# A change to a kernel

A Trainium2 kernel in raw Bass. Each change is traced through the code before it is run; then its result is given, and at the end why.

## The inputs

From the reference program:

~~~python
D_MODEL = 1024
BATCH = 1
SEQ = 256
DEPTH = 2
GRID_W = 64
HEAD_DIM = 128
ATTN_WIDTH = D_MODEL
N_HEADS = ATTN_WIDTH // HEAD_DIM
N_KV_HEADS = 2
GROUP = N_HEADS // N_KV_HEADS
KV_WIDTH = N_KV_HEADS * HEAD_DIM
Q_BLOCK = 128
ROPE_THETA = 10000.0
ROPE_HALF = HEAD_DIM // 2
POOL_WINDOWS = (2, 4, 8, 16)
N_POOL_GROUPS = 4
POOL_WIDTH = D_MODEL // 2
POOL_GROUP_DIM = POOL_WIDTH // N_POOL_GROUPS
IN_COLS = ATTN_WIDTH + 2 * KV_WIDTH + POOL_WIDTH + 2 * D_MODEL
N_PEER_HEADS = 8
PEER_QUERY_DIM = 512
SUBKEY_DIM = PEER_QUERY_DIM // 2
N_KEYS = 128
N_EXPERTS = N_KEYS * N_KEYS
PEER_TOPK = 16
TOKEN_BLOCK = 128
N_ADA = 6
EPS = 1e-6
DEPTH_2 = 4
N_MIXERS = 3
HEAD_DIM_2 = 64
ROT_DIM = HEAD_DIM_2 // 4
ROPE_THETA_2 = 500000.0
NORM_EPS = 1e-6
D_FF = 4 * D_MODEL
DIFF_HEADS = D_MODEL // (2 * HEAD_DIM_2)
DIFF_QK_WIDTH = DIFF_HEADS * 2 * HEAD_DIM_2
DIFF_V_DIM = 2 * HEAD_DIM_2
DIFF_IN = 2 * DIFF_QK_WIDTH + DIFF_HEADS * DIFF_V_DIM
DENSE_Q_BLOCK = 128
MOBA_TOPK = 3
def setup_inputs(seed=0):
    out = dict(first_inputs(seed))
    for name, value in second_inputs(seed + 1).items():
        if name != "x":
            out[name + "_2"] = value
    return out
def setup_inputs(seed=0):
    import zlib
    import numpy as np
    out = dict(_drawn_inputs(seed))
    spreads = {}
    factors = {'q_norm_w': 8.0,
     'k_norm_w': 8.0,
     'pool_scale': 2.972,
     'mlp_norm_g_2': 3.204,
     'diff_lam_q2_2': 4.059,
     'diff_subln_g_2': 3.852,
     'swa_b_in_2': 25.668,
     'swa_sinks_2': 18.377,
     'final_norm_g_2': 7.86}
    for name, (base, spread) in spreads.items():
        noise = np.random.default_rng([zlib.crc32(name.encode()), seed]).standard_normal(out[name].shape)
        drawn = base * np.exp(spread * noise) if base else spread * noise
        out[name] = __import__('jax').numpy.asarray(drawn.astype(out[name].dtype))
    for name, factor in factors.items():
        out[name] = (out[name] * factor).astype(out[name].dtype)
    return out
~~~

## The kernel

This version passes the check below. Parts that the changes do not touch are left out, as marked.

~~~python
from contextlib import ExitStack
import concourse.bass as bass
import numpy as np
from concourse import mybir
F32 = mybir.dt.float32
F32R = mybir.dt.float32r
I32 = mybir.dt.int32
U32 = mybir.dt.uint32
ALU = mybir.AluOpType
ACT = mybir.ActivationFunctionType
AX = mybir.AxisListType.X
P = 128
D = 1024
S = 256
NT = S // P
KC = D // P
UC = 512
RING = 4
RING2 = 2
NPC = 4
# ... lines 21 to 23 left out
HD1 = 128
# ... lines 25 to 27 left out
NKEY = 128
NEXP = NKEY * NKEY
TOPK = 16
GB = 8
# ... lines 32 to 45 left out
COFF = {}
CW = 0
# ... lines 48 to 50 left out
CRES = COFF["m8"][0]
def const_table():
    t = np.zeros((P, CW), np.float32)
    def put(name, a):
        lo, hi = COFF[name]
# ... lines 56 to 69 left out
    for w in POOL_WINDOWS:
        lo = np.clip(tok - w // 2, 0, S)
# ... lines 72 to 108 left out
class Counts:
    def __init__(self, ring=RING):
        self.ring = ring
        self.unit = 0
# ... lines 113 to 119 left out
        self.out = 0
        self.slot = [0] * ring
    def next_slot(self):
        s = self.unit % self.ring
# ... lines 124 to 132 stand in the diff
        "expert_u", "expert_v", "final_norm_w"]
INS2 = ["positions_2", "attn_norm_g_2", "mlp_norm_g_2", "diff_w_in_2", "diff_w_out_2",
        "diff_lam_q1_2", "diff_lam_k1_2", "diff_lam_q2_2", "diff_lam_k2_2", "diff_subln_g_2",
        "moba_w_in_2", "moba_w_out_2", "swa_w_in_2", "swa_b_in_2", "swa_sinks_2", "swa_w_out_2",
        "mlp_w_up_2", "mlp_w_down_2", "final_norm_g_2"]
def program(nc, T, out):
    with ExitStack() as ctx:
        def sb(name, shape, dt=F32):
            return ctx.enter_context(nc.sbuf_tensor(name, shape, dt))
        def sem(name):
            return ctx.enter_context(nc.semaphore(name))
        ctx.enter_context(nc.allow_non_contiguous_dma(reason="small parameter vectors"))
        const = sb("const", [P, CRES])
        def cst(name):
            lo, hi = COFF[name]
            return const[:, lo:hi]
# ... lines 149 to 155 left out
        proj = sb("proj", [P, NT, 4096])
        ring_at = nc.sbuf_base
        ring = sb("ring", [P, RING, KC, UC])
        vbuf_at = nc.sbuf_base
        vbuf = sb("vbuf", [P, GB, D])
        rowb = sb("rowb", [P, 2, D])
        prow = sb("prow", [P, P])
        pcol = sb("pcol", [P, P])
        modc = sb("modc", [P, 48])
        cact = sb("cact", [P, KC])
        aff = sb("aff", [P, 4, KC])
        wrow = sb("wrow", [P, 4, P])
# ... lines 168 to 193 left out
        lin = ctx.enter_context(nc.psum_tensor("lin", [P, 4, 512], F32))
        psT = ctx.enter_context(nc.psum_tensor("psT", [P, 2, 512], F32))
        psS = ctx.enter_context(nc.psum_tensor("psS", [P, 2, 512], F32))
# ... lines 197 to 211 left out
        ring3 = ring[:, 3, :, :].rearrange("p k n -> p (k n)")
        ring2 = ring[:, 2, 2:8, :].rearrange("p k n -> p (k n)")
        pr1 = pr[:, :, :, :].rearrange("p a b s -> p (a b s)")
        def vrow(i):
            if i < 8:
                return vbuf[:, i, :]
            if i < 12:
                return ring3[:, (i - 8) * D:(i - 7) * D]
            return ring2[:, (i - 12) * D:(i - 11) * D] if i < 15 else pr1
        def idx_at(cb):
            return psS[:, 0, 32 * (cb % 2):32 * (cb % 2) + TOPK]
        def w_at(cb):
# ... lines 224 to 229 stand in the diff
        def split_tensor(name, shape, at):
            return nc.alloc_sbuf_tensor_at(name, shape, F32R, offset=at)
        ws = split_tensor("weights_split", [P, NPC, 2, D], ring_at + 2 * 4 * KC * UC)
        xh = split_tensor("xT_high", [P, KC, S], xT_at)
        xl = split_tensor("xT_low", [P, KC, S], vbuf_at + 2 * 4 * D)
        a_s = split_tensor("act_split", [P, 2, 2, 4 * S], proj_at)
        def rl(b):
            return proj[:, 1, b * 1024:(b + 1) * 1024]
        def raw_piece(slot, p, kind, w):
            if kind == "block":
                return ring[:, slot, :, p * P:(p + 1) * P]
            return ring[:, slot, :, :].rearrange("p k n -> p (k n)")[:, p * w:(p + 1) * w]
        def part(p, which, kind, w):
# ... lines 243 to 248 stand in the diff
        x_ready = sem("x_ready")
        n_sq = sem("norm_squares")
        n_rec = sem("norm_reciprocal")
        n_rstd = sem("norm_rstd")
        xn_ready = sem("xn_ready")
        tr_done = sem("transposed")
        tr_used = sem("transposes_copied")
        lin_done = sem("linear_done")
        lin_used = sem("linear_copied")
        p_tr = sem("params_transposed")
        p_col = sem("params_in_columns")
        s_cact = sem("c_activated")
        s_ada = sem("ada_done")
        acc_ready = sem("ada_partial_sums_ready")
# ... lines 263 to 278 left out
        sk_ld = [sem(f"sub_keys_loaded{i}") for i in range(2)]
# ... lines 280 to 313 left out
        achain = sem("act_step")
        pchain = sem("pool_step")
        s_out = sem("output_stored")
# ... lines 317 to 324 stand in the diff
                   idx_ready, u_free, v_free, h_ready, gate_ready, gelu_ready,
                   s_m8, ri_ready, it_done, it_used, rw_ready, wt_done, wst_ready,
                   rl_done, a_done, dchain, achain]]
# ... lines 328 to 331 left out
        def layer_end(eng, l):
            eng.sem_inc(arrive, 1)
            wait_loop(eng, go, l + 1)
# ... lines 335 to 353 stand in the diff
                sp.dma_start(prow[0:48, :], T["ada_b"][l].rearrange("(r j) -> r j", j=P)).then_inc(s_par, 16)
                sp.dma_start(prow[48:56, :], T["norm_mix_w"][l].rearrange("(r j) -> r j", j=P)).then_inc(s_par, 16)
# ... lines 356 to 370 stand in the diff
                for n in range(2):
                    unit(C, cols_of(T["w_attn_o"][l], n * UC, UC), (lin_done, n + 9))
                for n in range(2):
                    unit(C, cols_of(T["w_out"][l], n * UC, UC), (lin_done, n + 13))
                def head_loads(h, j, first):
                    if first:
                        sp.wait_ge(lin_done, 9 + j)
                    else:
                        wait_loop(sp, q_done, h - 1)
                    sp.dma_start(ring[:, j, :, :], cols_of(T["w_query"][l], h * UC, UC)
                                 if isinstance(h, int) else
                                 T["w_query"][l].rearrange("(k p) (h n) -> h p k n", p=P, n=UC)[h]).then_inc(ld[j], 16)
                    if first:
                        sp.wait_ge(lin_done, 13)
# ... lines 385 to 394 stand in the diff
                sp.wait_ge(x_ready, 2)
                wait_loop(sp, arrive, 4 * l + 4, alone=True)
                for group in cleared:
                    for s in group:
                        sp.sem_clear(s)
                sp.sem_inc(go, 1)
            C = Counts(RING2)
            sp.dma_start(rowb[:, 0, :], T["final_norm_w"].rearrange("(a d) -> a d", a=1).to_broadcast([P, D])).then_inc(s_par, 16)
            sp.dma_start(rowb[:, 1, :], T["final_norm_g_2"].rearrange("(a d) -> a d", a=1).to_broadcast([P, D])).then_inc(s_par, 16)
            sp.dma_start(prow[0:32, :], T["attn_norm_g_2"].rearrange("l (r j) -> (l r) j", j=P)).then_inc(s_par, 16)
            sp.dma_start(prow[32:64, :], T["mlp_norm_g_2"].rearrange("l (r j) -> (l r) j", j=P)).then_inc(s_par, 16)
            sp.dma_start(posi[:, :], T["positions_2"].rearrange("a (t p) -> p (a t)", p=P)).then_inc(s_par, 16)
            sp.dma_start(wrow[:, 0:2, :], T["diff_subln_g_2"].rearrange("(a l) d -> a l d", a=1).to_broadcast([P, 2, P])).then_inc(s_par, 16)
            sp.dma_start(sinks[:, :], T["swa_sinks_2"].to_broadcast([P, 16])).then_inc(s_par, 16)
            sp.dma_start(bias_row[:, 0:SWA_IN], T["swa_b_in_2"].to_broadcast([P, SWA_IN])).then_inc(s_par, 16)
            for i, m in enumerate(MIXERS2):
                slot = i // 3
                if m is DIFF:
                    if slot:
                        sp.wait_ge(lam_x, 1)
                    for v, name in enumerate(("q1", "k1", "q2", "k2")):
                        sp.dma_start(lamv[:, v, :], T[f"diff_lam_{name}_2"][slot:slot + 1, :].to_broadcast([P, HD2])).then_inc(lam_e, 16)
# ... lines 417 to 419 left out
                def unit2(src, kc=KC, cols=UC):
                    slot, _ = C.next_slot()
                    if C.unit > RING2:
                        sp.wait_ge(lo_ready, NPC * (C.unit - RING2))
                    dst = ring[:, slot, :, :].rearrange("p k n -> p (k n)")[:, 0:kc * cols]
                    sp.dma_start(dst.rearrange("p (k n) -> p k n", k=kc), src).then_inc(ld[slot], 16)
# ... lines 426 to 434 left out
                with sp.Fori(0, 3) as r:
                    for k, src in enumerate((down[2 * r], up[2 * r + 2], down[2 * r + 1], up[2 * r + 3])):
# ... lines 437 to 439 left out
                        sp.dma_start(dst.rearrange("p (k n) -> p k n", k=KC if k % 2 else 4), src).then_inc(ld[at], 16)
# ... lines 441 to 444 left out
            sp.wait_ge(xn_ready, 2)
# ... lines 446 to 448 left out
        def _(pe):
            def tr_group(C, srcs):
                if C.tr >= 2:
                    pe.wait_ge(tr_used, C.tr - 1)
                for n, src in enumerate(srcs):
                    mm = pe.transpose(psT[:, C.tr % 2, n * P:(n + 1) * P], src, ident)
                mm.then_inc(tr_done, 1)
# ... lines 456 to 459 left out
            def norm(C):
                C.norm += 1
                C.xn += 2
                pe.wait_ge(xn_ready, C.xn)
                tr_all(C, xn)
            def linear(C, lhs, kc, rhs, cols):
                pair = 2 * (C.lin % 2)
                if C.lin >= 2:
                    pe.wait_ge(lin_used, C.lin - 1)
                for t in range(NT):
                    for k in range(kc):
                        mm = pe.matmul(lin[:, pair + t, 0:cols], lhs[:, k, t * P:(t + 1) * P], rhs[:, k, :],
                                       start=(k == 0), stop=(k == kc - 1))
                C.lin += 1
                return mm.then_inc(lin_done, 1)
            def linear_units(C, lhs, n, cols=UC):
                for _ in range(n):
                    slot, landed = C.next_slot()
                    pe.wait_ge(ld[slot], landed)
                    w = ring[:, slot, :, :].rearrange("p k n -> p (k n)")[:, 0:KC * cols].rearrange("p (k n) -> p k n", k=KC)
                    linear(C, lhs, KC, w, cols)
            def attention(C, m):
                pe.wait_ge(lin_used, C.lin)
                tr0 = C.tr
                if C.tr:
                    pe.wait_ge(tr_used, C.tr)
# ... lines 486 to 494 left out
                pe.wait_ge(tr_used, C.tr)
                for i in range(m.nsub + 4):
                    if i < m.nsub:
                        g = C.sc + i
                        qb, kb, lo, hi = m.score_operands(i)
                        if g >= 2:
                            pe.wait_ge(sc_used, g - 1)
                        for t in range(NT):
                            n = m.keys(t)
                            mm = pe.matmul(psS[:, g % 2, t * S:t * S + n], qkT[lo:hi, qb, t * P:(t + 1) * P],
                                           qkT[lo:hi, kb, 0:n], start=True, stop=True)
                        mm.then_inc(sc_done, 1)
                    o = m.head_at(i, 2)
                    if o is not None:
# ... lines 509 to 512 left out
                        for n, (kt, t) in enumerate(m.blocks()):
                            mm = pe.transpose(psT[:, g % 2, n * P:(n + 1) * P],
                                              pr[:, g % 2, t, kt * P:(kt + 1) * P], ident)
                        mm.then_inc(pt_done, 1)
# ... lines 517 to 521 left out
            def values(C, m, o):
# ... lines 523 to 528 left out
                for t in range(NT):
                    mine = [(n, kt) for n, (kt, tt) in enumerate(m.blocks()) if tt == t]
                    for n, kt in mine:
                        mm = pe.matmul(lin[:, g % 2, t * m.width:(t + 1) * m.width],
# ... lines 533 to 540 stand in the diff
                    mm = pe.matmul(row[n], ones, acc, start=True, stop=True)
                else:
                    for j in range(4):
                        mm = pe.matmul(psS[:, 0, 4 * n + j:4 * n + j + 1], acc[:, j * P:(j + 1) * P], ones[:, 0:1],
# ... lines 545 to 558 stand in the diff
                for n in range(8):
                    slot, landed = UNIT_AT["in", n]
                    pe.wait_ge(ld[slot], landed)
                    linear(C, xT, KC, ring[:, slot, :, :], UC)
                    for a in {0: [4], 1: [5], 2: [6], 6: [7], 7: [8, 9]}.get(n, []):
                        ada_sum(a)
# ... lines 565 to 568 left out
                for g in range(NPG):
                    for kt in range(NT):
                        lo = COFF["pool"][0] + (g * NT + kt) * S
                        mm = pe.matmul(psS[:, g // 2, (g % 2) * S:(g % 2 + 1) * S],
                                       proj[:, kt, 1536 + g * P:1536 + (g + 1) * P], const[:, lo:lo + S],
                                       start=(kt == 0), stop=(kt == NT - 1))
# ... lines 575 to 580 stand in the diff
                mm.then_inc(pl_mm, 1)
                ada_sum(11)
                pe.wait_ge(tok_ready, 1)
                tr_all(C, tokb)
                pe.wait_ge(tr_used, C.tr)
                for n in range(2):
                    slot, landed = C.next_slot()
# ... lines 588 to 596 stand in the diff
                for n in range(2):
# ... lines 598 to 603 stand in the diff
                def query(h, j, first):
                    wait_loop(pe, sk_ld[j], 16 if isinstance(h, int) and h < 2 else (h - j) * 8 + 16)
                    if not (isinstance(h, int) and h == 0):
                        wait_loop(pe, ps_used, h)
                        wait_loop(pe, q_used, h)
                        wait_loop(pe, sk_used, h)
                    for q in range(2):
                        for c in range(2):
                            mm = pe.transpose(psT[:, 0, (2 * q + c) * NKEY:(2 * q + c + 1) * NKEY],
                                              skn[:, j, q, c * P:(c + 1) * P], ident)
                    mm.then_inc(sk_done, 1)
                    wait_loop(pe, ld[j], (h - j) * 8 + 16 * (qbase + 1))
                    for b in (2, 3, 0, 1):
                        if b == 0:
                            wait_loop(pe, sk_used, h + 1)
                        for k in range(KC):
                            mm = pe.matmul(psT[:, b // 2, (b % 2) * S:(b % 2 + 1) * S], ring[:, j, k, b * P:(b + 1) * P],
                                           xT[:, k, :], start=(k == 0), stop=(k == KC - 1))
                    mm.then_inc(q_done, 1)
                    wait_loop(pe, q_used, h + 1)
                    for t in range(NT):
                        for q in range(2):
                            for c in range(2):
                                mm = pe.matmul(psS[:, 1, (2 * t + q) * NKEY:(2 * t + q + 1) * NKEY],
                                               qTx[:, 2 * q + c, t * P:(t + 1) * P], skT[:, 2 * q + c, :],
                                               start=(c == 0), stop=(c == 1))
                    mm.then_inc(ps_done, 1)
                def indices_by_pair(c, cb):
# ... lines 632 to 634 left out
                    pe.matmul(idx_at(cb), rep_i[:, cb % 2, :], cst("g16"), start=True, stop=True,
                              skip_group_check=True).then_inc(it_done, 1)
                def weights_by_pair(h, j, t, ahead=True):
# ... lines 638 to 642 left out
                    pe.matmul(w_at(cb), rep_w, cst("g16"), start=True, stop=True, skip_group_check=True).then_inc(wt_done, 1)
                def expert_sum(h, j, t, ahead=True):
# ... lines 645 to 647 left out
                    for s in range(NSET):
# ... lines 649 to 651 left out
                        for half in range(2):
                            for b in range(4):
                                mm = pe.matmul(lin[32 * b:32 * b + 32, 2 * half + t, :], wst[:, cb % 2, 4 * b + s, :],
                                               vrow(SETROWS * s + b)[:, half * 512:(half + 1) * 512], start=False, stop=False,
                                               skip_group_check=True)
                        mm.then_inc(v_free, 1)
# ... lines 658 to 661 left out
                pe.wait_ge(tr_used, C.tr)
                pe.wait_ge(lin_used, C.lin)
                for b in range(4):
                    mm = pe.matmul(lin[:, b, :], ident, cst("zero"), start=True, stop=False, skip_group_check=True)
# ... lines 666 to 680 left out
                for b in range(4):
                    mm = pe.matmul(lin[:, b, :], ident, cst("zero"), start=False, stop=True, skip_group_check=True)
                mm.then_inc(lin_done, 2)
# ... lines 684 to 693 left out
            def linear2(cols):
# ... lines 695 to 697 left out
                for p in range(NPC):
                    pe.wait_ge(lo_ready, NPC * C.unit + p + 1)
                    for t in range(NT):
                        for kk in range(2):
# ... lines 702 to 704 left out
                            mm = three(lin[:, pair + t, 0:cols], (xh[:, k, tok], xl[:, k, tok]), w,
# ... lines 706 to 716 left out
            for i, m in enumerate(MIXERS2):
# ... lines 718 to 737 left out
                def up(n, b, q0):
                    if not (isinstance(n, int) and n + ub < 2):
                        wait_loop(pe, rl_done, n + (ub - 1))
                    for p in range(NPC):
                        wait_loop(pe, lo_ready, q0 + (p + 1))
                        for k in range(KC):
                            w = [ws[:, p, q, k * P:(k + 1) * P] for q in range(2)]
                            mm = three((psT, psS)[b][:, p // 2, (p % 2) * S:(p % 2 + 1) * S], w,
                                       (xh[:, k, :], xl[:, k, :]), k == 0, k == KC - 1)
                        mm.then_inc(pc_used, 1)
                def down(n, b, q0):
                    wait_loop(pe, a_done, n + (ub + 1))
                    for p in range(NPC):
                        wait_loop(pe, lo_ready, q0 + (p + 1))
                        for t in range(NT):
                            a = [a_s[:, b, q, p * S + t * P:p * S + (t + 1) * P] for q in range(2)]
                            for half in range(2):
                                w = [ws[:, p, q, half * 512:(half + 1) * 512] for q in range(2)]
                                mm = three(lin[:, 2 * half + t, :], a, w, False, False)
                        mm.then_inc(pc_used, 1)
                def last_down(n, b, q0):
                    pe.wait_ge(a_done, n + (ub + 1))
                    for half in range(2):
                        for p in range(NPC):
                            pe.wait_ge(lo_ready, q0 + (p + 1))
                            for t in range(NT):
                                a = [a_s[:, b, q, p * S + t * P:p * S + (t + 1) * P] for q in range(2)]
                                w = [ws[:, p, q, half * 512:(half + 1) * 512] for q in range(2)]
                                mm = three(lin[:, 2 * half + t, :], a, w, False, p == NPC - 1)
                            if half == 1:
                                mm.then_inc(pc_used, 1)
                        if half == 0:
                            mm.then_inc(lin_done, 1)
# ... lines 771 to 783 left out
        def _(act):
            chain = [0]
            def link(ins):
                chain[0] += 1
                ins.then_inc(achain, 1)
                act.wait_ge(achain, chain[0])
            def norm(C):
                if C.x:
                    act.wait_ge(x_ready, C.x)
                n = C.norm
                for t in range(NT):
                    if t:
                        act.wait_ge(n_sq, 2 * n + 1)
                    elif n:
                        act.wait_ge(n_rstd, n)
                    act.activation(tokb[:, 0, :], x[:, t, :], ACT.Square, accum_out=st[:, t:t + 1]).then_inc(n_sq, 1)
                act.wait_ge(n_rec, n + 1)
                act.activation(st[:, 4:6], st[:, 2:4], ACT.Sqrt).then_inc(n_rstd, 1)
                C.norm += 1
                C.xn += 2
            def attention(C, m):
                for i in range(m.nsub + 2):
# ... lines 806 to 813 left out
                    if i < m.nsub:
# ... lines 815 to 832 left out
                        if m is SWA:
                            a = act.activation(st[:, 20 + 2 * (g % 2):22 + 2 * (g % 2)], st[:, 12 + 2 * (g % 2):14 + 2 * (g % 2)],
                                               ACT.Exp, bias=sinks[:, i:i + 1])
# ... lines 836 to 847 stand in the diff
                    pair = 2 * (C.lin % 2)
                    a = act.activation(proj[:, :, n * UC:(n + 1) * UC], lin[:, pair:pair + 2, :],
                                       ACT.Copy if n < 4 else ACT.Sigmoid)
                    a.then_inc(lin_used, 1)
# ... lines 852 to 855 left out
                attention(C, GQA)
                act.wait_ge(pl_mm, 1)
                act.wait_ge(pv_done, C.out)
# ... lines 859 to 864 stand in the diff
                C.x += 1
                act.wait_ge(tr_used, 4 + 5 + 4)
                norm(C)
# ... lines 868 to 900 left out
            def row_squares(C):
                act.wait_ge(x_ready, C.x)
                n = C.norm
                for t in range(NT):
                    if t:
                        act.wait_ge(n_sq, 2 * n + 1)
                    act.activation(tokb[:, 0, :], x[:, t, :], ACT.Square, accum_out=st[:, t:t + 1]).then_inc(n_sq, 1)
                C.norm += 1
            def row_rstd(C, i):
                act.wait_ge(n_rec, C.norm)
                act.activation(st[:, 4:6], st[:, 2:4], ACT.Sqrt).then_inc(n_rstd, 1)
                act.wait_ge(n_rstd, i + 2)
            def high_at(slot, landed, q0, kind, w, first=False):
                wait_loop(act, ld[slot], landed)
                for p in range(NPC):
                    if not first:
                        wait_loop(act, pc_used, q0 + (p + 1 - NPC))
                    act.activation(part(p, 0, kind, w), raw_piece(slot, p, kind, w), ACT.Copy).then_inc(hi_ready, 1)
# ... lines 919 to 922 left out
            def xT_high(C, gains):
                for k in range(0, KC, 2):
                    act.wait_ge(tr_done, C.tr + 1)
# ... lines 926 to 1001 left out
        def _(dve):
            chain = [0]
            def link(ins):
                chain[0] += 1
                ins.then_inc(dchain, 1)
                dve.wait_ge(dchain, chain[0])
# ... lines 1008 to 1010 left out
            def restart_chain():
                dve.sem_clear(dchain)
                chain[0] = 0
# ... lines 1014 to 1149 left out
            def probs(C, m, s):
# ... lines 1151 to 1159 left out
                for t in range(NT):
# ... lines 1161 to 1168 left out
                    else:
                        ins = dve.scalar_tensor_tensor(out=pr[:, o % 2, t, 0:n], in0=rope_t[:, 2 * (g % 2) + t, 0:n], scalar=rt,
                                                       in1=pr[:, o % 2, t, 0:n], op0=ALU.mult, op1=ALU.add)
# ... lines 1172 to 1175 left out
            def head_rms(src, heads, lo, ready):
                for t in range(NT):
                    for name, (a, n) in enumerate(heads):
                        sq = xn[:, t, 0:n * P]
                        link(dve.tensor_tensor(sq, src[:, t, a:a + n * P], src[:, t, a:a + n * P], ALU.mult))
                        link(dve.tensor_reduce(st[:, lo:lo + n], sq.rearrange("p (h d) -> p h d", d=P), AX, ALU.add))
                        lo += n
                r = st[:, 24:lo]
                link(dve.tensor_scalar(r, r, 1.0 / P, EPS, ALU.mult, ALU.add))
# ... lines 1185 to 1216 stand in the diff
                dve.wait_ge(p_tr, 1)
# ... lines 1218 to 1231 stand in the diff
                head_rms(proj, ((0, NQ1), (D, NKV1)), 24, 1)
                for t in range(NT):
                    for h in range(NQ1 + NKV1):
                        sl = proj[:, t, h * P:(h + 1) * P]
                        gain = wrow[:, 0 if h < NQ1 else 1, :]
# ... lines 1237 to 1240 left out
                    v = proj[:, t, 0:nh * P].rearrange("p (h r e f) -> p h r e f", r=2, e=2, f=32)
                    tmp = xn[:, :, :].rearrange("p t d -> p (t d)")
                    for r in range(2):
# ... lines 1244 to 1253 left out
                        link(dve.tensor_tensor(x2, tt[2], tt[3], ALU.add))
                for n in range(7, 10):
                    ada_unit(n)
# ... lines 1257 to 1259 left out
                dve.wait_ge(lin_used, C.lin)
# ... lines 1261 to 1263 left out
                for n in (10, 11):
                    ada_unit(n)
                for half in range(2):
# ... lines 1267 to 1272 stand in the diff
                    gc = (2048 if n < 2 else 3072) + (n % 2) * UC
                    for t in range(NT):
                        to = xn[:, t, cols] if n < 2 else tokb[:, t, cols]
                        link(dve.tensor_tensor(to, lin[:, pair + t, :], proj[:, t, gc:gc + UC], ALU.mult))
                    dve.sem_inc(lin_used, 1)
                    C.lin += 1
# ... lines 1279 to 1287 stand in the diff
                    link(dve.max_index(iu[:, 0:8], v[:, 0:8], src))
                    link(dve.match_replace(work, v[:, 0:8], src, -3e38))
                    link(dve.max(v[:, 8:16], work))
                    link(dve.max_index(iu[:, 8:16], v[:, 8:16], work))
                def topk(h, j, t):
                    cb = NT * j + t
                    restart_chain()
                    if t == 0:
                        wait_loop(dve, ps_done, h + 1)
                        link(dve.tensor_copy(topb[:, :, 0, :], psS[:, 1, :].rearrange("p (a n) -> p a n", n=NKEY)))
# ... lines 1298 to 1317 left out
                        link(dve.tensor_tensor(m(2 + q), down(posfl[:, q, :]), along(cst("iota")), ALU.is_equal))
# ... lines 1319 to 1335 left out
                def dots(h, j, t, ahead=True):
                    cb = NT * j + t
                    c = (h - j) * 2 + cb
                    for k in range(TOPK):
                        n = 16 * cb + k
                        wait_loop(dve, u_ld[n % GB], l * LANDED + (h - j) * 64 + 16 * (n // GB + 1))
                        dve.tensor_tensor_reduce(ubuf[:, n % GB, :], ubuf[:, n % GB, :], tokb[:, t, :], 1.0, 0.0,
                                                 ALU.mult, ALU.add, hdot[:, cb, k:k + 1]).then_inc(h_ready, 1)
# ... lines 1344 to 1585 left out
def kernel(**inputs):
# ... lines 1587 to 1590 left out
    for name in INS1 + INS2:
        a = np.ascontiguousarray(inputs[name])
        arrays[f"in_{name}"] = a
        tensors[name] = nc.dram_tensor(f"in_{name}", a.shape, mybir.dt.from_np(a.dtype), kind="ExternalInput").ap()
    arrays["in_consts"] = const_table()
    tensors["consts"] = nc.dram_tensor("in_consts", (P, CW), F32, kind="ExternalInput").ap()
# ... lines 1597 to 1600 left out
~~~

## The check

Each version is built for the chip and then run in the instruction-level simulator with its race detector on. The run must end, and the outputs must be finite and agree with the reference within bounds. A version can fail by a data race, a semaphore race, a deadlock, NaN or inf, wrong values, a read of memory that it has not written, or a refusal by the build. The simulator fills memory that was never written with NaN and refuses most reads of bytes that still belong to an earlier tile.

## Change 1, to the kernel above

~~~diff
--- before.py
+++ after.py
@@ -124,9 +124,9 @@
         self.unit += 1
         self.slot[s] += 1
         return s, 16 * self.slot[s]
-FIRST_UNITS = ([("ada", n) for n in range(4)]
-               + [("in", 0), ("ada", 4), ("in", 1), ("ada", 5), ("in", 2), ("ada", 6), ("in", 3), ("in", 4),
+FIRST_UNITS = ([("in", 0), ("ada", 4), ("in", 1), ("ada", 5), ("in", 2), ("ada", 6), ("in", 3), ("in", 4),
                   ("ada", 7), ("in", 5), ("ada", 8), ("in", 6), ("in", 7), ("ada", 9), ("ada", 10), ("ada", 11)])
+NMIX = 4
 UNIT_AT = {u: (i % RING, 16 * (i // RING + 1)) for i, u in enumerate(FIRST_UNITS)}
 INS1 = ["x", "c", "ada_w", "ada_b", "norm_mix_w", "w_in", "q_norm_w", "k_norm_w", "w_attn_o",
         "pool_mix_w", "pool_scale", "w_pool_o", "w_out", "norm_ffn_w", "w_query", "sub_keys",
@@ -224,6 +224,9 @@
             return psS[:, 0, 32 * (cb % 2) + 16:32 * (cb % 2) + 32]
         mixw = vbuf[:, 7, 512:1024].rearrange("p (g n) -> p g n", g=NPG)
         ones = vbuf[:, 7, 0:P]
+        mix_at = [[proj[:, t, 0:4 * UC].rearrange("p (k n) -> p k n", n=UC) for t in range(2)],
+                  [vbuf[:, 4 + 2 * t:6 + 2 * t, :].rearrange("p b (k n) -> p (b k) n", n=UC) for t in range(2)]]
+        mix_sums = modc[:, 0:4 * NMIX]
         ada_acc = rope_t[:, :, :].rearrange("p (a b) n -> p a (b n)", a=2)
         sc2 = xn[:, :, :].rearrange("p t (b n) -> p (t b) n", n=256)
         bias_row = vbuf[:, 0:2, :].rearrange("p a d -> p (a d)")
@@ -243,6 +246,12 @@
             a = ws[:, p, which, 0:w]
             return a.rearrange("p (k n) -> p k n", k=KC) if kind == "block" else a
         s_const = sem("const_loaded")
+        s_c = sem("c_loaded")
+        s_wide = sem("wide_params_loaded")
+        pre_ld = [sem(f"first_mix_unit_loaded{i}") for i in range(NMIX)]
+        pre_acc = sem("first_mix_partial_sums_ready")
+        pre_sum = sem("first_mix_sums_done")
+        mix_ld = [sem(f"next_mix_slot_loaded{i}") for i in range(2)]
         s_par = sem("params_loaded")
         s_poolw = sem("pool_weights_loaded")
         ld = [sem(f"ring_slot_loaded{i}") for i in range(RING)]
@@ -317,8 +326,8 @@
         arrive = sem("layer_arrived")
         go = sem("layer_go")
         waits_met = sem("waits_met")
-        cleared = [ld, sk_ld, [s_par, s_poolw, x_ready, n_sq, n_rec, n_rstd,
-                   xn_ready, tr_done, tr_used, lin_done, lin_used, p_tr, p_col, s_cact, s_ada,
+        cleared = [ld, sk_ld, mix_ld, [s_par, s_wide, s_poolw, x_ready, n_sq, n_rec, n_rstd,
+                   xn_ready, tr_done, tr_used, lin_done, lin_used, p_tr, p_col, s_ada,
                    acc_ready, qk_ready, hn_sq, hn_rs, sc_done, sc_used, sm_max,
                    ex_done, pn_done, pt_copied, pt_done, pv_done, pv_used, pl_mm, pl_cp, tok_ready,
                    merged_ready, sk_done, sk_used, q_done, q_used, ps_done, ps_used,
@@ -335,19 +344,25 @@
         block = ctx.enter_context(nc.Block())
         @block.sync
         def _(sp):
-            sp.dma_start(const[:, :], T["consts"][:, 0:CRES]).then_inc(s_const, 16)
-            sp.dma_start(x[:, :, :], T["x"][0].rearrange("(t p) d -> p t d", p=P)).then_inc(s_const, 16)
             used = []
             def unit(C, src, used_up, kc=KC, cols=UC):
                 n = C.unit
                 slot, _ = C.next_slot()
                 if n >= RING:
                     sp.wait_ge(*used[n - RING])
+                else:
+                    sp.wait_ge(pre_acc, n + 1)
                 used.append(used_up)
                 dst = ring[:, slot, :, :].rearrange("p k n -> p (k n)")[:, 0:kc * cols]
                 sp.dma_start(dst.rearrange("p (k n) -> p k n", k=kc), src).then_inc(ld[slot], 16)
             def cols_of(w, lo, n):
                 return w.rearrange("(k p) n -> p k n", p=P)[:, :, lo:lo + n]
+            sp.dma_start(cact[:, :], T["c"].rearrange("a (k p) -> p (a k)", p=P)).then_inc(s_c, 16)
+            for n in range(NMIX):
+                if n == 2:
+                    sp.dma_start(x[:, :, :], T["x"][0].rearrange("(t p) d -> p t d", p=P)).then_inc(s_const, 16)
+                sp.dma_start(ring[:, n, :, :], cols_of(T["ada_w"][0], n * UC, UC)).then_inc(pre_ld[n], 16)
+            sp.dma_start(const[:, :], T["consts"][:, 0:CRES]).then_inc(s_const, 16)
             with sp.Fori(0, DEPTH) as l:
                 C = Counts()
                 used.clear()
@@ -356,15 +371,16 @@
                 sp.dma_start(prow[56:64, :], T["norm_ffn_w"][l].rearrange("(r j) -> r j", j=P)).then_inc(s_par, 16)
                 sp.dma_start(prow[64:72, :], T["c"].rearrange("a (r j) -> (a r) j", j=P)).then_inc(s_par, 16)
                 sp.dma_start(prow[72:76, :], T["pool_scale"][l].rearrange("(r j) -> r j", j=P)).then_inc(s_par, 16)
-                sp.dma_start(wrow[:, 0, :], T["q_norm_w"][l].rearrange("(a d) -> a d", a=1).to_broadcast([P, HD1])).then_inc(s_par, 16)
-                sp.dma_start(wrow[:, 1, :], T["k_norm_w"][l].rearrange("(a d) -> a d", a=1).to_broadcast([P, HD1])).then_inc(s_par, 16)
-                sp.dma_start(mixw[:, :, :], T["pool_mix_w"][l].rearrange("g c d -> c g d")).then_inc(s_par, 16)
-                for g in range(2):
-                    lo = (3 * g + 2) * D
-                    sp.dma_start(rowb[:, g, :], T["ada_b"][l][lo:lo + D].rearrange("(a d) -> a d", a=1).to_broadcast([P, D])).then_inc(s_par, 16)
-                for kind, n in FIRST_UNITS:
+                for i, (kind, n) in enumerate(FIRST_UNITS):
+                    if i == 2:
+                        sp.dma_start(wrow[:, 0, :], T["q_norm_w"][l].rearrange("(a d) -> a d", a=1).to_broadcast([P, HD1])).then_inc(s_wide, 16)
+                        sp.dma_start(wrow[:, 1, :], T["k_norm_w"][l].rearrange("(a d) -> a d", a=1).to_broadcast([P, HD1])).then_inc(s_wide, 16)
+                        sp.dma_start(mixw[:, :, :], T["pool_mix_w"][l].rearrange("g c d -> c g d")).then_inc(s_wide, 16)
+                        for g in range(2):
+                            lo = (3 * g + 2) * D
+                            sp.dma_start(rowb[:, g, :], T["ada_b"][l][lo:lo + D].rearrange("(a d) -> a d", a=1).to_broadcast([P, D])).then_inc(s_wide, 16)
                     if kind == "ada":
-                        unit(C, cols_of(T["ada_w"][l], n * UC, UC), (acc_ready, n + 1))
+                        unit(C, cols_of(T["ada_w"][l], n * UC, UC), (acc_ready, n - NMIX + 1))
                     else:
                         unit(C, cols_of(T["w_in"][l], n * UC, UC), (lin_done, n + 1))
                 sp.dma_start(poolw, T["w_pool_o"][l].rearrange("(k p) n -> p k n", p=P)).then_inc(s_poolw, 16)
@@ -385,10 +401,16 @@
                     else:
                         wait_loop(sp, sk_done, h - 1)
                     sp.dma_start(skn[:, j, :, :], T["sub_keys"][l].rearrange("h q n d -> h n q d")[h]).then_inc(sk_ld[j], 16)
+                sp.wait_ge(s_ada, 8)
+                for n in range(NMIX):
+                    if n >= 2:
+                        sp.wait_ge(acc_ready, 8 + n - 1)
+                    for t in range(2):
+                        sp.dma_start(mix_at[n % 2][t], cols_of(T["ada_w"][1 - l], n * UC, UC)[:, 4 * t:4 * t + 4, :]).then_inc(mix_ld[n % 2], 16)
+                    if n < 2:
+                        head_loads(n, n, True)
                 sp.wait_ge(p_tr, 1)
                 sp.dma_start(m8[:, :], T["consts"][:, CRES:CW]).then_inc(s_m8, 16)
-                head_loads(0, 0, True)
-                head_loads(1, 1, True)
                 with sp.Fori(1, PH // 2) as hp:
                     for j in range(2):
                         head_loads(2 * hp + j, j, False)
@@ -533,8 +555,15 @@
                                        probsT[:, n * P:(n + 1) * P], proj[:, kt, a:b],
                                        start=(kt == 0), stop=(kt == mine[-1][1]))
                 mm.then_inc(pv_done, 1)
+            def mix_sum(n, ready, done):
+                acc = ada_acc[:, n % 2, :]
+                pe.wait_ge(*ready)
+                for j in range(4):
+                    mm = pe.matmul(psS[:, 0, 256 + 4 * n + j:256 + 4 * n + j + 1], acc[:, j * P:(j + 1) * P],
+                                   cst("iota")[:, 1:2], start=True, stop=True, skip_group_check=True)
+                mm.then_inc(done, 1)
             def ada_sum(n):
-                pe.wait_ge(acc_ready, n + 1)
+                pe.wait_ge(acc_ready, n - NMIX + 1)
                 acc = ada_acc[:, n % 2, :]
                 row = {4: psS[:, 1, :], 5: psT[:, 1, :], 10: lin[:, 2, :], 11: lin[:, 3, :]}
                 if n in row:
@@ -545,14 +574,14 @@
                                        start=True, stop=True)
                 mm.then_inc(s_ada, 1)
             pe.wait_ge(s_const, 32)
+            for n in range(NMIX):
+                mix_sum(n, (pre_acc, n + 1), pre_sum)
             with pe.Fori(0, DEPTH) as l:
                 C = Counts()
                 for _ in FIRST_UNITS:
                     C.next_slot()
-                pe.wait_ge(s_par, 160)
+                pe.wait_ge(s_par, 80)
                 pe.transpose(psT[:, 0, 0:76], prow[0:76, :], ident[0:76, 0:76]).then_inc(p_tr, 1)
-                for n in range(4):
-                    ada_sum(n)
                 C.tr = 0
                 norm(C)
                 pe.wait_ge(tr_used, C.tr)
@@ -575,6 +604,7 @@
                 mm.then_inc(pl_mm, 1)
                 ada_sum(10)
                 pe.wait_ge(pl_cp, 1)
+                pe.wait_ge(s_wide, 80)
                 for g in range(NPG):
                     mm = pe.matmul(psS[:, g // 2, (g % 2) * S:(g % 2 + 1) * S], mixw[:, g, :], mT[:, g, :],
                                    start=True, stop=True)
@@ -588,9 +618,11 @@
                     pe.wait_ge(ld[slot], landed)
                     linear(C, xT, KC, ring[:, slot, :, :], UC)
                 pe.wait_ge(pl_cp, 2)
+                mix_sum(0, (acc_ready, 9), s_ada)
                 pe.wait_ge(s_poolw, 16)
                 for n in range(2):
                     linear(C, mixT, 4, poolw[:, :, n * UC:(n + 1) * UC], UC)
+                mix_sum(1, (acc_ready, 10), s_ada)
                 pe.wait_ge(merged_ready, 1)
                 tr_all(C, xn)
                 pe.wait_ge(tr_used, C.tr)
@@ -598,6 +630,8 @@
                     slot, landed = C.next_slot()
                     pe.wait_ge(ld[slot], landed)
                     linear(C, xT, KC, ring[:, slot, :, :], UC)
+                for n in range(2, NMIX):
+                    mix_sum(n, (acc_ready, 9 + n), s_ada)
                 norm(C)
                 pe.wait_ge(tr_used, C.tr)
                 qbase = C.slot[0]
@@ -836,12 +870,12 @@
                         a.then_inc(ex_done, 1)
                 C.sc += m.nsub
                 C.out += m.nout
+            act.wait_ge(s_c, 16)
+            act.activation(cact[:, :], cact[:, :], ACT.Silu).then_inc(s_cact, 1)
             act.wait_ge(s_const, 32)
             with act.Fori(0, DEPTH) as l:
                 C = Counts()
                 chain[0] = 0
-                act.wait_ge(p_col, 1)
-                act.activation(cact[:, :], pcol[:, 64:72], ACT.Silu).then_inc(s_cact, 1)
                 norm(C)
                 for n in range(8):
                     act.wait_ge(lin_done, C.lin + 1)
@@ -859,6 +893,7 @@
                 act.activation(mT.rearrange("p a s -> p (a s)"), psS[:, :, :].rearrange("p b n -> p (b n)"), ACT.Copy).then_inc(pl_cp, 1)
                 act.wait_ge(pl_mm, 2)
                 act.wait_ge(pt_done, C.out)
+                act.wait_ge(p_col, 1)
                 for g in range(NPG):
                     a = act.activation(mixT[:, g, :], psS[:, g // 2, (g % 2) * S:(g % 2 + 1) * S], ACT.Copy, scale=pcol[:, 72 + g:73 + g])
                 a.then_inc(pl_cp, 1)
@@ -1185,32 +1220,48 @@
                 link(dve.reciprocal(r, r))
                 dve.sem_inc(hn_sq, 1)
                 dve.wait_ge(hn_rs, ready)
+            def partial_sums(acc, w, ready):
+                link(dve.tensor_scalar(acc, w[0], cact[:, 0:1], None, ALU.mult))
+                for k in range(1, KC):
+                    ins = dve.scalar_tensor_tensor(out=acc, in0=w[k], scalar=cact[:, k:k + 1], in1=acc,
+                                                   op0=ALU.mult, op1=ALU.add)
+                    if k < KC - 1:
+                        link(ins)
+                ins.then_inc(ready, 1)
             def ada_unit(n):
                 slot, landed = UNIT_AT["ada", n]
                 dve.wait_ge(ld[slot], landed)
-                if n >= 2:
-                    dve.wait_ge(s_ada, n - 1)
-                acc = ada_acc[:, n % 2, :]
-                link(dve.tensor_scalar(acc, ring[:, slot, 0, :], cact[:, 0:1], None, ALU.mult))
-                for k in range(1, KC):
-                    ins = dve.scalar_tensor_tensor(out=acc, in0=ring[:, slot, k, :], scalar=cact[:, k:k + 1], in1=acc,
-                                                   op0=ALU.mult, op1=ALU.add)
-                    if k < KC - 1:
-                        link(ins)
-                ins.then_inc(acc_ready, 1)
+                if n - NMIX >= 2:
+                    dve.wait_ge(s_ada, n - NMIX - 1)
+                partial_sums(ada_acc[:, n % 2, :], [ring[:, slot, k, :] for k in range(KC)], acc_ready)
+            def next_mix_unit(n):
+                dve.wait_ge(mix_ld[n % 2], 32 * (n // 2 + 1))
+                dve.wait_ge(s_ada, 8 + n - 1)
+                partial_sums(ada_acc[:, n % 2, :], [mix_at[n % 2][k // 4][:, k % 4, :] for k in range(KC)], acc_ready)
             def mod_columns(a, w):
                 lo = 24 * a
-                dve.wait_ge(s_ada, 6 * a + 4)
-                link(dve.tensor_tensor(modc[:, lo:lo + 16], psS[:, 0, lo:lo + 16], pcol[:, lo:lo + 16], ALU.add))
+                if a:
+                    dve.wait_ge(s_ada, 6)
+                sums = psS[:, 0, lo:lo + 16] if a else mix_sums[:, :]
+                link(dve.tensor_tensor(modc[:, lo:lo + 16], sums, pcol[:, lo:lo + 16], ALU.add))
                 link(dve.tensor_scalar(aff[:, a, :], modc[:, lo + 8:lo + 16], 1.0, None, ALU.add))
                 link(dve.tensor_tensor(aff[:, a, :], aff[:, a, :], pcol[:, w:w + 8], ALU.mult))
             def gate_row(a, half, src):
-                dve.wait_ge(s_ada, 6 * a + 5 + half)
+                dve.wait_ge(s_ada, 6 * a + 1 + half)
                 row = rowb[:, a, half * UC:(half + 1) * UC]
                 link(dve.tensor_tensor(row, row, src, ALU.add))
-            dve.wait_ge(s_const, 32)
             dve.memset(base_f[:, :], 0.0).then_inc(pchain, 1)
             dve.wait_ge(pchain, 1)
+            dve.wait_ge(s_cact, 1)
+            for n in range(NMIX):
+                dve.wait_ge(pre_ld[n], 16)
+                if n >= 2:
+                    dve.wait_ge(pre_sum, n - 1)
+                partial_sums(ada_acc[:, n % 2, :], [ring[:, n, k, :] for k in range(KC)], pre_acc)
+            dve.wait_ge(s_const, 32)
+            dve.wait_ge(pre_sum, NMIX)
+            link(dve.tensor_copy(mix_sums[:, :], psS[:, 0, 256:256 + 4 * NMIX]))
+            restart_chain()
             with dve.Fori(0, DEPTH) as l:
                 C = Counts()
                 chain[0] = 0
@@ -1218,14 +1269,12 @@
                 link(dve.memset(ones, 1.0))
                 dve.tensor_copy(pcol[:, 0:76], psT[:, 0, 0:76]).then_inc(p_col, 1)
                 dve.wait_ge(p_col, 1)
-                dve.wait_ge(s_cact, 1)
-                for n in range(4):
-                    ada_unit(n)
                 mod_columns(0, 48)
                 norm(C)
                 tr_all(C, aff[:, 0, :], modc[:, 0:8])
                 for n in range(4, 7):
                     ada_unit(n)
+                dve.wait_ge(s_wide, 80)
                 gate_row(0, 0, psS[:, 1, :])
                 gate_row(0, 1, psT[:, 1, :])
                 dve.wait_ge(lin_used, 3)
@@ -1267,6 +1316,8 @@
                     gate_row(1, half, lin[:, 2 + half, :])
                 tr_all(C)
                 for n in range(4):
+                    if n < 2:
+                        next_mix_unit(n)
                     dve.wait_ge(lin_done, C.lin + 1)
                     pair = 2 * (C.lin % 2)
                     cols = slice((n % 2) * UC, (n % 2 + 1) * UC)
@@ -1279,9 +1330,13 @@
                 link(dve.tensor_tensor(xn[:, :, :], xn[:, :, :], tokb[:, :, :], ALU.add))
                 dve.sem_inc(merged_ready, 1)
                 tr_all(C)
+                for n in range(2, NMIX):
+                    next_mix_unit(n)
                 residual(C, rowb[:, 0, :])
                 norm(C)
                 tr_all(C, aff[:, 1, :], modc[:, 24:32])
+                dve.wait_ge(s_ada, 8 + NMIX)
+                link(dve.tensor_copy(mix_sums[:, :], psS[:, 0, 256:256 + 4 * NMIX]))
                 dve.sem_inc(u_free, GB)
                 def top16(src, work, n, v, iu):
                     link(dve.max(v[:, 0:8], src))
~~~

### Trace

1. Diff inventory, in order.
- `FIRST_UNITS` loses `("ada", 0..3)`; `NMIX = 4` appears; `UNIT_AT` shifts.
- New views: `mix_at[0]` over `proj[:, t, 0:2048]`, `mix_at[1]` over `vbuf` rows 4-7, `mix_sums` over `modc[:, 0:16]`.
- New semaphores `s_c`, `s_wide`, `pre_ld`, `pre_acc`, `pre_sum`, `mix_ld`. `mix_ld` and `s_wide` join `cleared`; `s_cact` leaves it.
- SP: loads of `c`, four units, `x` and `const` move before the loop; the wide parameters move to `s_wide`; the `acc_ready` thresholds shift; a next-mix loop interleaves `mix_at` loads with `head_loads`.
- PE: `mix_sum` writes `psS[:, 0, 256:272]`; calls are placed before the loop and around the late linears.
- ACT: Silu on `cact` moves before the loop; a `p_col` wait is added before `mixT`.
- DVE: `partial_sums`, `next_mix_unit`, new thresholds, and `mix_sums` copies.

2. Prologue. Does each buffer have a writer before its first read? ACT waits `s_c` 16, applies Silu to `cact` and increments `s_cact`. DVE waits `s_cact` 1 and `pre_ld[n]` 16, then builds `ada_acc`. For n=2 it waits `pre_sum` 1, so PE has finished with slot 0; for n=3 it waits 2. PE waits `s_const` 32 (16 from `x`, 16 from `const`) before it reads `cst("iota")[:, 1:2]`. The lines that build iota are left out. DVE copies `psS` columns 256-271 after `pre_sum` 4. The waits chain and this part ends.

3. Ring reuse by the first in-loop units. For n=0 to 3, `unit` waits `pre_acc` n+1, and that increment sits on the last DVE read of `ring[:, n]`. In layer 1 `pre_acc` is still 4, since it is not in `cleared`, and the layer barrier separates the layers. The loads are ordered.

4. Renumbered ada units. Ada 4 to 11 now give `acc_ready` 1 to 8 and `s_ada` 1 to 8. `ada_unit(6)` waits `s_ada` 1, which is ada 4, the previous user of slot 0. `gate_row(0, 0)` waits 1 (ada 4), and `gate_row(1, 0)` waits 7 (ada 10). `mod_columns(1, …)` waits 6, covering ada 9. `psS` columns 24-39 match `4 * n + j` for n=6 to 9. All consistent.

5. Parameter counts. Five loads to `prow` remain on `s_par`: 5 × 16 = 80, matching PE's wait. `wrow` twice, `mixw` and two `rowb` halves give 80 on `s_wide`, matching DVE and PE. DVE's wait precedes `gate_row` and `head_rms`. Both counts agree.

6. Do the `mix_at` loads overwrite live data? SP waits `s_ada` 8, raised by `ada_sum(11)`. On PE that follows the pool matmuls that read `proj` 1536-2047 and the second pool matmul that reads `mixw`. `ones` is read for the last time in `ada_sum(11)` itself. The Trainium skill states that matmuls start and complete in program order, so those PE reads are over. The gates at `proj` 2048 and above are not covered by `mix_at[0]`. The two buffers are free on the printed lines.

7. Order of late work on PE, with `lin_done` counted. The eight "in" linears give 8. The two `w_attn_o` linears give 9 and 10. Then come `mix_sum(0, (acc_ready, 9), s_ada)` and the two `poolw` linears, 11 and 12. Then `mix_sum(1, (acc_ready, 10), s_ada)`, then `pe.wait_ge(merged_ready, 1)` and the transposes, and only then the two `w_out` linears, 13 and 14. SP's own `unit(C, cols_of(T["w_out"]...), (lin_done, n + 13))` agrees with this numbering.

8. SP's next-mix loop, trip n=0. After `s_ada` 8 it issues two loads, bringing `mix_ld[0]` to 32, and calls `head_loads(0, 0, True)`. That waits `lin_done` 9, loads `ring[:, 0]`, then under `if first:` runs `sp.wait_ge(lin_done, 13)` before the `skn` load. Trip n=1, with the `mix_at[1]` loads, begins only after that wait is met.

9. What does `lin_done` 13 need? PE must pass `mix_sum(1, (acc_ready, 10), s_ada)`. The first eight `acc_ready` increments are ada 4-11 and the ninth is `next_mix_unit(0)`, so the tenth comes from `next_mix_unit(1)`. That call begins `dve.wait_ge(mix_ld[1], 32)`. Nothing printed increments `mix_ld[1]` except SP's trip n=1, which step 8 places after `lin_done` 13, and the still later trip n=3. So SP waits for PE's 13th linear, PE waits for DVE's tenth sum, and DVE waits for SP's second load: a cycle.

10. Could another line break it? DVE alone stops the run too: it blocks at n=1 of `for n in range(4)`, so `merged_ready` is never raised and PE cannot reach `w_out`. The other `lin_done` increment printed for this layer, `mm.then_inc(lin_done, 2)`, follows the expert sums, which come later on PE. `lin_done` starts layer 0 at zero, so no stale value helps. The queues of SP, PE and DVE are followed in program order. The blockage is met in layer 0 on every schedule.

11. Remaining places. `mix_sum` into `psS` bank 0 follows `pe.wait_ge(pl_cp, 2)`, after ACT's read for `mixT`; that closes. `next_mix_unit(0)` waits `s_ada` 7, freeing slot 0 from ada 10; that closes. `T["ada_w"][1 - l]` gives indices 1 and 0, both in bounds. `mix_ld` reaches 32 and 64 per slot, matching `32 * (n // 2 + 1)`, although the loads for n=2 are never reached.

12. Weighing. The printed lines show no earlier race and no unwritten read. The cycle of steps 8 and 9 is certain and comes first: SP held at `lin_done` 13, DVE at `mix_ld[1]` 32, PE short of its 13th linear. The forecast is a deadlock in the first layer.

Verdict before the run: it deadlocks (chance of passing: 3 in 100).

### Result

The version deadlocked.

~~~text
DeadlockException: Deadlock detected!
simulate(): machine quiescent with 40 timeline(s) still parked — deadlock:
  Core 0: DVE waits for SP, SP waits for PE, PE waits for ACT, ACT waits for DVE.
  The program has branches, so an instruction said to be still to come may never run.
  Core 0: DVE is stuck at I-9619 (EventSemaphore, just before kernel.py:1224): next_mix_slot_loaded1 (Sem110) is 0 and mu
~~~

## Trying a fix

Steps 8 and 9 found this: DVE's stop at next_mix_slot_loaded1, still 0, is `mix_ld[1]` in `next_mix_unit(1)`. The message is cut before the required count. PE stops even before `mix_sum(1, ...)`: its twelfth linear needs `lin_used` 10. SP must issue the second mix load before `head_loads`.

~~~diff
--- before.py
+++ after.py
@@ -408,6 +408,6 @@
                     for t in range(2):
                         sp.dma_start(mix_at[n % 2][t], cols_of(T["ada_w"][1 - l], n * UC, UC)[:, 4 * t:4 * t + 4, :]).then_inc(mix_ld[n % 2], 16)
-                    if n < 2:
-                        head_loads(n, n, True)
+                for j in range(2):
+                    head_loads(j, j, True)
                 sp.wait_ge(p_tr, 1)
                 sp.dma_start(m8[:, :], T["consts"][:, CRES:CW]).then_inc(s_m8, 16)
~~~

All four mix loads now precede SP's wait for `lin_done` 13. Loads 2 and 3 need only `acc_ready` 9 and 10, which DVE raises without any head load. Each `mix_ld` still reaches 32, then 64 after its first count was consumed. Semaphore totals and buffers are unchanged. The remaining risk is a race or wrong value behind the old stop, since the late mix sums, the layer change and left-out buffer placements have not yet been exercised. Chance of passing: 83 in 100.

The patched version passed the check.

The run confirms that the reordered loads end the deadlock and that the late mix sums and the second layer agree; the patched version was not run on a chip. The patch cures the fault. "SP must issue the second mix load before `head_loads`" is too strong: only `lin_done` 13 inside it had to come later. The first two `w_query` loads now also follow SP's waits for `acc_ready` 9 and 10.

## Why change 1 failed

The rule comes from the code: a wait must not stand, on its own queue, ahead of a load that its increment depends on. Before the change the wait for `lin_done` 13 was harmless, because no printed work before linear 13 needed a later SP load. A chip would hang too: the Trainium skill's page "Debugging Trainium Hangs" lists unsatisfiable semaphore waits as a cause.

The trace in hindsight. Steps 8 and 9 decided the verdict, and step 8 holds.

Step 9 is false in one link, "PE waits for DVE's tenth sum". PE does not get as far as `mix_sum(1, (acc_ready, 10), s_ada)`: `lin_used` is 8 from ACT plus 1 from DVE, so the wait for 10 holds PE first. The cycle closes either way. The message runs from PE to DVE by way of ACT. That fits this wait, since ACT also increments `lin_used`, but by the printed code the tenth increment of the layer is DVE's, after `next_mix_unit(1)`. The message itself warns that an instruction said to be still to come may never run.

Step 1 is false where it says that the loads of `x` and `const` move before the loop. They stood before it already, and the change only reorders them among the new loads. The verdict does not rest on this.

The result settles step 10's question whether another line breaks the cycle: none does. The iota values of step 2 rested on left-out lines; the patched version's pass bears them out.

To carry over. When new loads are interleaved with existing load helpers on one queue, list every wait inside each helper, and check that none needs work which itself waits for a load issued later on that queue.
